# A change to a kernel

A Trainium2 kernel in Tile. Each change is traced through the code before it is run; then its result is given, and at the end why.

## The inputs

From the reference program:

~~~python
D_MODEL = 1024
BATCH = 1
SEQ = 512
DEPTH = 2
MIX_WIDTH = D_MODEL
N_GROUPS = 4
GROUP_WIDTH = MIX_WIDTH // N_GROUPS
EPS = 1e-6
ROPE_THETA = 10000.0
MLA_HEADS = 4
MLA_NOPE = 64
MLA_ROPE = 32
MLA_V = GROUP_WIDTH // MLA_HEADS
MLA_Q_LORA = 256
MLA_KV_LORA = 128
ATTN_BLOCK = 128
SG_HEADS = 4
SG_CHUNK = 128
SG_HALF = GROUP_WIDTH
HG_HEADS = 4
HG_KEY = 128
HG_VAL = GROUP_WIDTH // HG_HEADS
HG_CHUNK = 64
RET_HEADS = 4
RET_QK = 64
RET_V = GROUP_WIDTH // RET_HEADS
RET_CHUNK = 128
D_FF = 2816
PLE_DIM = 256
IN_SPLITS = (MLA_Q_LORA, MLA_KV_LORA, MLA_ROPE,
             SG_HALF, SG_HALF,
             HG_HEADS * HG_KEY, HG_HEADS * HG_KEY, HG_HEADS * HG_VAL, HG_HEADS * HG_VAL,
             RET_HEADS * RET_QK, RET_HEADS * RET_QK, RET_HEADS * RET_V, RET_HEADS * RET_V)
IN_WIDTH = sum(IN_SPLITS)
kernel_name = 'hybrid_parallel_mla_sgu_hgrn2_retention_macaron'
_first_inputs = setup_inputs
_narrow_inputs = setup_inputs
~~~

The reference program's inputs, by name, type and shape:

~~~text
x: float32 [1, 512, 1024]
p: float32 [2, 1, 512, 256]
positions: int32 [1, 512]
ffn1_norm: float32 [2, 1024]
ffn1_w_gate: float32 [2, 1024, 2816]
ffn1_w_up: float32 [2, 1024, 2816]
ffn1_w_down: float32 [2, 2816, 1024]
mix_norm: float32 [2, 1024]
w_in: float32 [2, 1024, 3488]
mla_q_norm: float32 [2, 256]
mla_w_uq: float32 [2, 256, 384]
mla_kv_norm: float32 [2, 128]
mla_w_ukv: float32 [2, 128, 512]
sg_ln: float32 [2, 256]
sg_w_s: float32 [2, 4, 128, 128]
sg_b_s: float32 [2, 4, 128]
hg_lb_logits: float32 [2, 512]
hg_norm: float32 [2, 256]
ret_norm: float32 [2, 256]
w_out: float32 [2, 1024, 1024]
ffn2_norm: float32 [2, 1024]
ffn2_w_gate: float32 [2, 1024, 2816]
ffn2_w_up: float32 [2, 1024, 2816]
ffn2_w_down: float32 [2, 2816, 1024]
ple_norm: float32 [2, 1024]
ple_w_proj: float32 [2, 256, 1024]
ple_w_gate: float32 [2, 1024, 1024]
final_norm: float32 [1024]
~~~

## The kernel

This version passes the check below.

~~~python
import math
from contextlib import ExitStack
import numpy as np
import concourse.bass as bass
import concourse.tile as tile
from concourse import mybir
from concourse._compat import with_exitstack
F32 = mybir.dt.float32
F32R = mybir.dt.float32r
BF16 = mybir.dt.bfloat16
I32 = mybir.dt.int32
U8 = mybir.dt.uint8
AF = mybir.ActivationFunctionType
ALU = mybir.AluOpType
AX = mybir.AxisListType
P = 128
D = 1024
T = 512
L = 2
FF = 2816
KD = D // P
NF = FF // P
NFH = NF // 2
NB = T // P
PLE = 256
EPS = 1e-6
HS = 4
HV = 64
RET_QK = 64
RET_CHUNK = 128
MLA_SCALE = (64 + 32) ** -0.5
MAGIC = 12582912.0
TWO_PI = 2.0 * math.pi
C1 = 6.28125
C2 = float(np.float32(math.floor((TWO_PI - C1) * 2**20) / 2**20))
C3 = float(np.float32(TWO_PI - C1 - C2))
PI_LO = float(np.nextafter(np.float32(math.pi), np.float32(0.0)))
V_MIX, V_FFN1, V_FFN2, V_PLE, V_FINAL = 1, 0, 2, 3, 8
C_MLA = 9 * KD
C_LB = C_MLA + 3 * L
C_HG = C_LB + 4 * L
C_RET = C_HG + 2 * L
NCOL = C_RET + 2 * L
PARTS = (8, 7, 7)
WB = 1024
K_ID, K_CAUS, K_D32, K_TOP = 7, 7 + P, 7 + 2 * P, 7 + 2 * P + 32
K_NEG, K_LEV = K_TOP, K_TOP + P
K_ALL = K_LEV + 5 * 32
@with_exitstack
def trunk(ctx, tc, xT, pT, pos, wgu, wdn, winT, winN, wout, wpg, wpp, wmla,
          sgw, sgb, vecs, rows, cst, dec, out):
    nc = tc.nc
    pe, act, dve, pool = nc.tensor, nc.scalar, nc.vector, nc.gpsimd
    cp = ctx.enter_context(tc.tile_pool(name="const", bufs=1))
    hp = ctx.enter_context(tc.tile_pool(name="resid", bufs=1))
    up = ctx.enter_context(tc.tile_pool(name="units", bufs=1))
    wp = ctx.enter_context(tc.tile_pool(name="weights", bufs=1))
    tp = ctx.enter_context(tc.tile_pool(name="temps", bufs=1))
    sp = ctx.enter_context(tc.tile_pool(name="small", bufs=1))
    pp = ctx.enter_context(tc.tile_pool(name="psum", bufs=1, space=bass.MemoryType.PSUM))
    uid = [0]
    def nm(s):
        uid[0] += 1
        return f"{s}{uid[0]}"
    def unit(dt=F32, shape=(P, 2, T), name="u"):
        return up.tile(list(shape), dt, tag="u", bufs=24, name=nm(name))
    def t2(shape=(P, T), dt=F32, name="t"):
        return tp.tile(list(shape), dt, tag="t", bufs=6, name=nm(name))
    def stile(name="st"):
        return tp.tile([P, 10, P], F32, tag="st", bufs=4, name=nm(name))
    def small(cols, name="s"):
        return sp.tile([P, cols], F32, tag="s", bufs=10, name=nm(name))
    def dense(name="d"):
        return pp.tile([P, T], F32, tag="d", bufs=4, name=nm(name))
    def mps(name="m"):
        return pp.tile([P, T], F32, tag="m", bufs=4, name=nm(name))
    urgent = lambda: tc.high_priority(offset=6000)
    h = [hp.tile([P, T], F32, name=f"h{k}") for k in range(KD)]
    vec = cp.tile([P, NCOL], F32, name="vec")
    cs = cp.tile([P, K_TOP], F32, name="cs")
    ident = cs[:, K_ID:K_ID + P]
    caus = cs[:, K_CAUS:K_CAUS + P]
    mk = cp.tile([P, 5, 32], U8, name="mk")
    onesr = cp.tile([P, P], F32R, name="onesr")
    pool.memset(onesr.bitcast(F32), 1.0)
    blk = cp.tile([P, P], F32, name="blk")
    pool.memset(blk, 0.0)
    for p0 in (0, HV):
        pool.memset(blk[p0:p0 + HV, p0:p0 + HV], 1.0 / HV)
    idb = cp.tile([P, P], BF16, name="idb")
    negb = cp.tile([P, P], BF16, name="negb")
    def gain(i, k):
        return vec[:, i * KD + k:i * KD + k + 1]
    def load(src, cols=WB):
        raw = wp.tile([P, WB], F32, tag="raw", bufs=2, name=nm("wr"))
        nc.sync.dma_start(out=raw[:, :cols], in_=src)
        return raw
    def parts(raw, cols=WB, keep=False):
        if keep:
            hi, lo = (unit(F32R, (P, WB), name="wk") for _ in range(2))
        else:
            hi = wp.tile([P, WB], F32R, tag="whi", bufs=3, name=nm("wh"))
            lo = wp.tile([P, WB], F32R, tag="wlo", bufs=3, name=nm("wl"))
        act.copy(hi[:, :cols], raw[:, :cols])
        dve.tensor_tensor(lo[:, :cols], raw[:, :cols], hi[:, :cols].bitcast(F32), op=ALU.subtract)
        return hi, lo
    def weights(src, cols=WB, keep=False):
        with urgent():
            return parts(load(src, cols), cols, keep)
    def mm3(o, a, b, start, stop):
        i = pe.matmul(o, lhsT=a[0], rhs=b[0], start=start, stop=False)
        pe.matmul(o, lhsT=a[0], rhs=b[1], start=False, stop=False)
        pe.matmul(o, lhsT=a[1], rhs=b[0], start=False, stop=stop)
        return i
    def after(i, earlier):
        tc.add_manual_dep(getattr(i, "ins", i), getattr(earlier, "ins", earlier).name,
                          mybir.DependencyInfo(mybir.DependencyClass.NoSync, mybir.DependencyReason.SCHED_ONLY),
                          reason="slots in turn")
    def inturn(i, earlier):
        if earlier is not None:
            after(i, earlier)
        return i
    def wpart(w, c0, n=P):
        return w[0][:, c0:c0 + n], w[1][:, c0:c0 + n]
    def xpart(x, c0=0, n=T):
        return x[:, 0, c0:c0 + n], x[:, 1, c0:c0 + n]
    def split(src, g=None, name="x"):
        x = unit(F32R, name=name)
        if g is None:
            act.copy(x[:, 0], src)
            dve.tensor_tensor(x[:, 1], src, x[:, 0].bitcast(F32), op=ALU.subtract)
        else:
            act.activation(x[:, 0], src, AF.Copy, scale=g)
            dve.scalar_tensor_tensor(x[:, 1], src, g, x[:, 0].bitcast(F32), op0=ALU.mult, op1=ALU.subtract)
        return x
    def rsqrt(src, n):
        v, r, t = small(n), small(n), small(n)
        dve.tensor_scalar(v, src, EPS, None, op0=ALU.add)
        return newton(v, r, t)
    def newton(v, r, t):
        dve.tensor_scalar(r.bitcast(I32), v.bitcast(I32), -0.5, 1597463007.0, op0=ALU.mult, op1=ALU.add)
        for _ in range(3):
            newton_step(v, r, t)
        return r
    def newton_step(v, r, t):
        dve.tensor_tensor(t, r, r, op=ALU.mult)
        dve.scalar_tensor_tensor(t, t, -0.5, v, op0=ALU.mult, op1=ALU.mult)
        dve.scalar_tensor_tensor(r, t, 1.5, r, op0=ALU.add, op1=ALU.mult)
    def row_rsqrt(acc, n, last=None, v=None):
        a = [t2(dt=F32R, name="ac") for _ in range(2)]
        act.copy(a[0], acc)
        dve.tensor_tensor(a[1], acc, a[0].bitcast(F32), op=ALU.subtract)
        q = mps("ms")
        for i in range(2):
            pe.matmul(q, lhsT=onesr, rhs=a[i], start=i == 0, stop=i == 1)
        return ln_rsqrt(q, n, tp.tile([P, T], F32, tag="r", bufs=3, name=nm("r")), last,
                        v is not None and (v, t2(name="rt")))
    def ln_rsqrt(q, n, r, last=None, vt=None):
        v, t = vt or (t2(name="rv"), t2(name="rt"))
        dve.tensor_scalar(v, q, 1.0 / n, EPS, op0=ALU.mult, op1=ALU.add)
        i = act.preload_act_table_set("natural_log_exp_and_others")
        if last is not None:
            after(i, last)
        after(act.activation(t, v, AF.Ln), i)
        after(act.activation(r, t, AF.Exp, scale=-0.5), i)
        newton_step(v, r, t)
        return r
    def columns(r, tag):
        q = mps("rc")
        for i in range(NB):
            pe.transpose(q[:, i * P:(i + 1) * P], r[:, i * P:(i + 1) * P], ident)
        c = sp.tile([P, NB], F32, tag=tag, bufs=1, name=nm(tag))
        dve.tensor_copy(c, q[:, 0:T:P])
        return c
    class Norm:
        def __init__(self, gi):
            self.gi = gi
            self.x = [None] * KD
            self.acc = None
        def add(self, k):
            self.x[k] = split(h[k], gain(self.gi, k))
            self.square(k)
        def square(self, k):
            if self.acc is None:
                self.acc = tp.tile([P, T], F32, tag="acc", bufs=1, name=nm("acc"))
                act.activation(self.acc, h[k], AF.Square)
            else:
                sq = t2(name="sq")
                self.last = act.activation(sq, h[k], AF.Square)
                dve.tensor_tensor(self.acc, self.acc, sq, op=ALU.add)
        def scale(self, cols=False):
            with urgent():
                if not cols:
                    self.r = row_rsqrt(self.acc, D, self.last)
                    return self.r
                self.vx = tp.tile([P, T], F32, tag="vx", bufs=1, name=nm("vx"))
                self.r = row_rsqrt(self.acc, D, self.last, v=self.vx)
                c = columns(self.r, "rc")
                c2 = sp.tile([P, NB], F32, tag="rc2", bufs=1, name=nm("rc2"))
                dve.tensor_tensor(c2, c, c, op=ALU.mult)
                self.rc = [c, c2]
            return self.r
    def ffn(idx, norm, done, first=None, nextw=None, hook=None):
        x = norm.x
        r = norm.scale()
        rh = tp.tile([P, T], F32, tag="r", bufs=3, name=nm("rh"))
        act.mul(rh, r, 0.5)
        f0 = 0
        for n in PARTS:
            hid = []
            for f in range(f0, f0 + n):
                ps = []
                for m in range(2):
                    if first:
                        ps.append(first.pop(0))
                        continue
                    w = nextw.pop(0) if nextw else weights(wgu[idx, f, m])
                    o = dense("gu")
                    for k in range(KD):
                        mm3(o, wpart(w, k * P), xpart(x[k]), k == 0, k == KD - 1)
                    ps.append(o)
                g = t2(name="g")
                dve.tensor_tensor(g, ps[0], r, op=ALU.mult)
                act.activation(g, g, AF.Silu)
                dve.tensor_tensor(g, g, ps[1], op=ALU.mult)
                hid.append(split(g, name="hid"))
                if f == 4 and hook is not None:
                    hook()
            for m in range(KD):
                w = weights(wdn[idx, m, :, f0 * P:(f0 + n) * P], n * P)
                o = dense("dn")
                for f in range(n):
                    mm3(o, wpart(w, f * P), xpart(hid[f]), f == 0, f == n - 1)
                t = t2(name="dn")
                dve.tensor_tensor(t, o, rh, op=ALU.mult)
                dve.tensor_tensor(h[m], h[m], t, op=ALU.add)
                if f0 + n == NF:
                    done(m)
            f0 += n
    tabs = {}
    def tables():
        pin = t2((P, T), I32, name="pin")
        posf = tp.tile([P, T], F32, tag="r", bufs=3, name="posf")
        nc.scalar.dma_start(out=pin, in_=pos)
        dve.tensor_copy(posf, pin)
        def sine(dst, inv, phase, turn):
            a, n = t2(name="ang"), t2(name="turn")
            dve.tensor_scalar(a, posf, inv, None, op0=ALU.mult)
            dve.tensor_scalar(n, a, 1.0 / TWO_PI, turn, op0=ALU.mult, op1=ALU.add)
            dve.tensor_scalar(n, n, MAGIC, None, op0=ALU.add)
            dve.tensor_scalar(n, n, MAGIC, None, op0=ALU.subtract)
            for c in (C1, C2, C3):
                dve.scalar_tensor_tensor(a, n, -c, a, op0=ALU.mult, op1=ALU.add)
            dve.tensor_scalar(a, a, phase, PI_LO, op0=ALU.add, op1=ALU.min)
            dve.tensor_scalar(a, a, -PI_LO, None, op0=ALU.max)
            act.activation(dst, a, AF.Sin)
        tm = cp.tile([P, T], F32, name="tabM")
        sine(tm, cs[:, 0:1], cs[:, 1:2], cs[:, 2:3])
        dve.tensor_scalar(tm, tm, cs[:, 3:4], None, op0=ALU.mult)
        pool.memset(tm[0:64], 1.0)
        tabs["m"] = tm
        co, si = t2(name="co"), t2(name="si")
        sine(co, cs[:, 4:5], cs[:, 5:6], cs[:, 6:7])
        sine(si, cs[:, 4:5], 0.0, 0.0)
        for j, s in enumerate("qk"):
            dt_ = t2(name="dec")
            nc.scalar.dma_start(out=dt_, in_=dec[j])
            for nme, src in (("c", co), ("s", si)):
                tb = cp.tile([P, T], F32, name=f"tab{nme}{s}")
                dve.tensor_tensor(tb, src, dt_, op=ALU.mult)
                tabs[nme + s] = tb
        ms = t2((P, K_ALL - K_TOP), name="masks")
        nc.scalar.dma_start(out=ms, in_=cst[:, K_TOP:K_ALL])
        dve.tensor_copy(mk.rearrange("p a b -> p (a b)"), ms[:, K_LEV - K_TOP:])
        act.copy(idb, ident)
        act.copy(negb, ms[:, 0:P])
    def values_out(st, diag, v, hh):
        o = mps("ov")
        for j in range(NB):
            c0 = j * P
            for e in range(2):
                vj = v(j)[:, (hh + e) * HV:(hh + e + 1) * HV]
                oe = o[e * HV:(e + 1) * HV]
                end = pe.matmul(oe[:, c0:c0 + P], lhsT=vj, rhs=diag(e, j), start=j == 0, stop=j == NB - 1)
            if j < NB - 1:
                b0 = (0, 3, 5)[j]
                for e in range(2):
                    vj = v(j)[:, (hh + e) * HV:(hh + e + 1) * HV]
                    oe = o[e * HV:(e + 1) * HV]
                    pe.matmul(oe[:, c0 + P:T], lhsT=vj, rhs=st[e][:, 4 + b0:4 + b0 + NB - 1 - j],
                              start=False, stop=False)
        return o, end
    def group_norm(os, vx, gates, gcol):
        y, v, t = unit(name="y"), unit(name="gv"), unit(name="gt")
        for c in range(2):
            act.copy(y[:, c], os[c])
            last = act.activation(t[:, c], os[c], AF.Square)
            q = mps("gq")
            pe.matmul(q, lhsT=blk, rhs=t[:, c], start=True, stop=True)
            dve.scalar_tensor_tensor(v[:, c], vx, EPS, q, op0=ALU.mult, op1=ALU.add)
        rr = unit(name="gr")
        i = act.preload_act_table_set("natural_log_exp_and_others")
        after(i, last)
        after(act.activation(t, v, AF.Ln), i)
        after(act.activation(rr, t, AF.Exp, scale=-0.5), i)
        newton_step(v, rr, t)
        res = []
        dve.tensor_tensor(y, y, gates, op=ALU.mult)
        for c in range(2):
            dve.scalar_tensor_tensor(y[:, c], y[:, c], vec[:, gcol + c:gcol + c + 1], rr[:, c], op0=ALU.mult, op1=ALU.mult)
            res.append(split(y[:, c], name="yT"))
        return res
    def mixers(l, norm, done):
        x = norm.x
        r = norm.scale(True)
        rc = norm.rc
        def tsteps(j):
            w = weights(winT[l, j])
            o = dense("z")
            for k in range(KD):
                i = mm3(o, wpart(w, k * P), xpart(x[k]), k == 0, k == KD - 1)
                if k % 4 == 3:
                    yield i
            return o
        def tchunk(j):
            g = tsteps(j)
            while True:
                try:
                    next(g)
                except StopIteration as e:
                    return e.value
        def scaled(dst, j):
            o = tchunk(j)
            with urgent():
                dve.tensor_tensor(dst, o, r, op=ALU.mult)
        def natural(j, evac):
            os = [dense("n") for _ in range(NB)]
            for b in range(4):
                w = weights(winN[l, 4 * j + b])
                for i in range(NB):
                    for e in range(2):
                        k = 2 * b + e
                        m = mm3(os[i], xpart(x[k], i * P, P), wpart(w, e * T, T), k == 0, k == KD - 1)
                    if i % 2:
                        yield m
            with urgent():
                for i in range(NB):
                    evac(i, os[i])
        def nat_tile(name):
            a = [unit(name=name) for _ in range(2)]
            return lambda i: a[i // 2][:, i % 2]
        lbv = vec[:, C_LB:]
        if l:
            m_, e0, e1 = small(4), small(4), small(4)
            l0, l1 = lbv[:, 0:4], lbv[:, 4:8]
            dve.tensor_tensor(m_, l0, l1, op=ALU.max)
            dve.tensor_tensor(e0, l0, m_, op=ALU.subtract)
            dve.tensor_tensor(e1, l1, m_, op=ALU.subtract)
            act.activation(e0, e0, AF.Exp)
            act.activation(e1, e1, AF.Exp)
            dve.tensor_tensor(m_, e0, e1, op=ALU.add)
            dve.reciprocal(m_, m_)
            lb = sp.tile([P, 4], F32, tag="lb", bufs=1, name="lb")
            dve.tensor_tensor(e0, e0, m_, op=ALU.mult)
            dve.tensor_tensor(e1, e1, m_, op=ALU.mult)
            dve.tensor_tensor(lb, e0, e1, op=ALU.add)
            dve.tensor_tensor(lb, lb, e0, op=ALU.subtract)
            lbm1 = sp.tile([P, 4], F32, tag="lbm1", bufs=1, name="lbm1")
            dve.tensor_scalar(lbm1, lb, -1.0, None, op0=ALU.add)
        def hgrn_gates(b):
            q, kk, ff = unit(name="q"), unit(name="k"), unit(name="f")
            for e in range(2):
                hh = 2 * b + e
                k_, f_ = kk[:, e], ff[:, e]
                scaled(k_, 4 * b + e)
                act.activation(f_, k_, AF.Relu, scale=-1.0)
                i = act.activation(k_, k_, AF.Relu)
                ea, eb, s_ = t2(name="ea"), t2(name="eb"), t2(name="es")
                if e == 0:
                    t = act.preload_act_table_set("natural_log_exp_and_others")
                    after(t, i)
                    i = t
                after(act.activation(ea, f_, AF.Exp, scale=-1.0), i)
                after(act.activation(eb, k_, AF.Exp, scale=-1.0), i)
                dve.tensor_tensor(s_, ea, eb, op=ALU.add)
                act.activation(f_, s_, AF.Ln)
                act.activation(f_, f_, AF.Exp, scale=-1.0)
                dve.tensor_tensor(s_, s_, f_, op=ALU.mult)
                dve.scalar_tensor_tensor(s_, s_, 2.0, f_, op0=ALU.subtract, op1=ALU.mult)
                if l:
                    dve.scalar_tensor_tensor(ea, eb, lb[:, hh:hh + 1], ea, op0=ALU.mult, op1=ALU.add)
                    dve.scalar_tensor_tensor(k_, eb, lbm1[:, hh:hh + 1], s_, op0=ALU.mult, op1=ALU.mult)
                else:
                    dve.scalar_tensor_tensor(k_, eb, -1.0, s_, op0=ALU.mult, op1=ALU.mult)
                dve.scalar_tensor_tensor(f_, ea, -1.0, s_, op0=ALU.mult, op1=ALU.mult)
                o = tchunk(4 * b + 2 + e)
                with urgent():
                    act.copy(q[:, e], o)
            return q, kk, ff
        class Hgrn:
            def __init__(self, b, q, kk, ff, wait):
                self.b, self.q, self.k = b, q, kk
                self.st = stile("hst")[:, 0:8].rearrange("p (e j) t -> p e (j t)", e=2)
                pool.memset(self.st, 0.0)
                self.sc = tp.tile([P, 8, 32], F32, tag="sc", bufs=2, name=nm("sc"))
                dve.tensor_tensor(self.sc, self.near(wait),
                                  cs[:, K_D32:K_D32 + 32].unsqueeze(1).to_broadcast([P, 8, 32]), op=ALU.mult)
                dve.tensor_tensor(q, q, ff, op=ALU.mult)
                self.d = ff.rearrange("p e t -> p (e t)")
                self.d2 = stile("hd").rearrange("p a t -> p (a t)")
                self.at = 0
            def near(self, wait):
                o = mps("nr")
                for e in range(2):
                    for j in range(NB):
                        for g in range(4):
                            s_ = slice(j * P + 32 * g, j * P + 32 * g + 32)
                            n = (e * NB + j) * 32
                            inturn(pe.matmul(o[32 * g:32 * g + 32, n:n + 32], lhsT=self.k[:, e, s_],
                                             rhs=self.q[:, e, s_], start=True, stop=True), wait)
                            wait = None
                return o[:, 0:256].rearrange("p (n t) -> p n t", n=8)
            def stv(self, e):
                return self.st[:, e].rearrange("p (j t) -> p j t", j=NB)
            def level(self, lev, wait):
                w = 1 << lev
                q, k, st = self.q, self.k, self.st
                if lev < 5:
                    dve.copy_predicated(self.sc, mk[:, lev].unsqueeze(1).to_broadcast([P, 8, 32]), self.near(wait))
                elif lev == 5:
                    o = mps("lv")
                    for e in range(2):
                        for j in range(NB):
                            for g in range(2):
                                a0, n = j * P + 64 * g, (e * NB + j) * 32
                                inturn(pe.matmul(o[64 * g:64 * g + 32, n:n + 32], lhsT=k[:, e, a0:a0 + 32],
                                                 rhs=q[:, e, a0 + 32:a0 + 64], start=True, stop=True), wait)
                                wait = None
                    for e in range(2):
                        for g in range(2):
                            act.copy(self.stv(e)[64 * g:64 * g + 32, :, 64 * g + 32:64 * g + 64],
                                     o[64 * g:64 * g + 32, e * P:(e + 1) * P].rearrange("p (j t) -> p j t", j=NB))
                else:
                    o = mps("lv")
                    for e in range(2):
                        for j in range(NB):
                            a0, n = j * P, (e * NB + j) * 64
                            inturn(pe.matmul(o[0:64, n:n + 64], lhsT=k[:, e, a0:a0 + 64],
                                             rhs=q[:, e, a0 + 64:a0 + P], start=True, stop=True), wait)
                            wait = None
                    for e in range(2):
                        act.copy(self.stv(e)[0:64, :, 64:P],
                                 o[0:64, e * 256:(e + 1) * 256].rearrange("p (j t) -> p j t", j=NB))
                n = T // w
                d = self.d.rearrange("p (n s) -> p n s", s=2)
                def view(z, side):
                    return z.rearrange("p e (n s w) -> p (e n) s w", s=2, w=w)[:, :, side, :]
                dve.tensor_tensor(view(q, 1), view(q, 1), d[:, :, 0:1].to_broadcast([P, n, w]), op=ALU.mult)
                dve.tensor_tensor(view(k, 0), view(k, 0), d[:, :, 1:2].to_broadcast([P, n, w]), op=ALU.mult)
                nxt = self.d2[:, self.at:self.at + n]
                dve.tensor_tensor(nxt.unsqueeze(2), d[:, :, 0:1], d[:, :, 1:2], op=ALU.mult)
                self.d, self.at = nxt, self.at + n
            def out(self, v):
                b, q, k = self.b, self.q, self.k
                for e in range(2):
                    for g in range(4):
                        p0 = 32 * g
                        act.copy(self.stv(e)[p0:p0 + 32, :, p0:p0 + 32], self.sc[p0:p0 + 32, e * NB:(e + 1) * NB])
                kt = unit(name="kt")
                for e in range(2):
                    o = mps("kt")
                    for j in range(NB - 1):
                        pe.transpose(o[:, j * P:(j + 1) * P], k[:, e, j * P:(j + 1) * P], ident)
                    act.copy(kt[:, e, 0:384], o[:, 0:384])
                kv = mps("kv")[:, 0:384].rearrange("p (e j d) -> p e j d", e=2, j=3)
                for e in range(2):
                    for j in range(NB - 1):
                        pe.matmul(kv[:, e, j], lhsT=kt[:, e, j * P:(j + 1) * P],
                                  rhs=v(j)[:, (2 * b + e) * HV:(2 * b + e + 1) * HV], start=True, stop=True)
                s = t2((P, 2, 3, HV), name="hs")
                dve.tensor_copy(s[:, :, 0], kv[:, :, 0])
                for j in range(1, NB - 1):
                    for e in range(2):
                        dve.scalar_tensor_tensor(s[:, e, j], s[:, e, j - 1], self.d[:, e * NB + j:e * NB + j + 1],
                                                 kv[:, e, j], op0=ALU.mult, op1=ALU.add)
                o = mps("ov")
                for j in range(NB):
                    c = slice(j * P, (j + 1) * P)
                    for e in range(2):
                        hh = 2 * b + e
                        end = pe.matmul(o[e * HV:(e + 1) * HV, c], lhsT=v(j)[:, hh * HV:(hh + 1) * HV],
                                        rhs=self.st[:, e, c], start=j == 0, stop=False)
                for j in range(1, NB):
                    c = slice(j * P, (j + 1) * P)
                    for e in range(2):
                        end = pe.matmul(o[e * HV:(e + 1) * HV, c], lhsT=s[:, e, j - 1], rhs=q[:, e, c],
                                        start=False, stop=j == NB - 1)
                return o, end
        def ret_rot(j, s):
            tb = [tabs["c" + s], tabs["s" + s]]
            oa = yield from tsteps(12 + 2 * j)
            ob = yield from tsteps(13 + 2 * j)
            u = unit(name="rot")
            with urgent():
                t = t2(name="ro")
                dve.tensor_tensor(u[:, 0], oa, tb[0], op=ALU.mult)
                dve.tensor_tensor(t, ob, tb[1], op=ALU.mult)
                dve.tensor_tensor(u[:, 0], u[:, 0], t, op=ALU.subtract)
                t = t2(name="ro")
                dve.tensor_tensor(u[:, 1], oa, tb[1], op=ALU.mult)
                dve.tensor_tensor(t, ob, tb[0], op=ALU.mult)
                dve.tensor_tensor(u[:, 1], u[:, 1], t, op=ALU.add)
            hd = unit(name="rh")
            for hh in range(HS):
                for e in range(2):
                    p0 = 64 * (hh % 2) + 32 * e
                    nc.gpsimd.dma_start(out=hd[p0:p0 + 32, hh // 2], in_=u[32 * hh:32 * hh + 32, e])
            rot.append(hd)
        def ret_scores(kq, kk):
            st = stile("rst")
            o = mps("rd").rearrange("p (j t) -> p j t", j=NB)
            for j in range(NB):
                s_ = slice(j * P, (j + 1) * P)
                pe.matmul(o[:, j], lhsT=kk[:, s_], rhs=kq[:, s_], start=True, stop=True)
            dve.tensor_tensor(st[:, 0:4], o, caus.unsqueeze(1).to_broadcast([P, NB, P]), op=ALU.mult)
            o = mps("ro")
            pe.matmul(o[:, 0:384], lhsT=kk[:, 0:P], rhs=kq[:, P:T], start=True, stop=True)
            act.copy(st[:, 4:7], o[:, 0:384].rearrange("p (j t) -> p j t", j=3))
            o = mps("ro")
            pe.matmul(o[:, 0:256], lhsT=kk[:, P:2 * P], rhs=kq[:, 256:T], start=True, stop=True)
            pe.matmul(o[:, 256:384], lhsT=kk[:, 256:384], rhs=kq[:, 384:T], start=True, stop=True)
            act.copy(st[:, 7:10], o[:, 0:384].rearrange("p (j t) -> p j t", j=3))
            return st
        hg = [hgrn_gates(b) for b in range(2)]
        g0 = C_MLA + l * 3
        lat, rot = {}, []
        def latents():
            cqx = []
            acc = tp.tile([P, T], F32, tag="acc", bufs=1, name=nm("acc"))
            for e in range(2):
                o = yield from tsteps(10 + e)
                with urgent():
                    cqx.append(split(o, vec[:, g0 + e:g0 + e + 1]))
                    if e == 0:
                        act.activation(acc, o, AF.Square)
                    else:
                        sq = t2(name="sq")
                        act.activation(sq, o, AF.Square)
                        dve.tensor_tensor(acc, acc, sq, op=ALU.add)
            o = yield from tsteps(8)
            with urgent():
                ckx = split(o, vec[:, g0 + 2:g0 + 3])
                sq = t2(name="sq")
                act.activation(sq, o, AF.Square)
                v, t, rr = unit(name="lv"), unit(name="lt"), unit(name="lr")
                for e, (a, n) in enumerate(((acc, 256), (sq, P))):
                    q = mps("ms")
                    pe.matmul(q, lhsT=onesr.bitcast(F32), rhs=a, start=True, stop=True)
                    dve.tensor_scalar(t[:, e], q, 1.0 / n, None, op0=ALU.mult)
                    dve.scalar_tensor_tensor(v[:, e], norm.vx, EPS, t[:, e], op0=ALU.mult, op1=ALU.add)
                act.activation(t, v, AF.Ln)
                act.activation(rr, t, AF.Exp, scale=-0.5)
                newton_step(v, rr, t)
                rkv = rr[:, 1]
                tabq = t[:, 0]
                dve.scalar_tensor_tensor(tabq, rr[:, 0], MLA_SCALE, tabs["m"], op0=ALU.mult, op1=ALU.mult)
                rkvc = columns(rkv, "rkvc")
            op_ = yield from tsteps(9)
            with urgent():
                tr = t2(name="tr")
                dve.tensor_tensor(tr[64:P], tabs["m"][64:P], r[64:P], op=ALU.mult)
                ta, tb = t2(name="ka"), t2(name="kb")
                dve.tensor_tensor(ta[64:96], op_[64:96], tr[64:96], op=ALU.mult)
                dve.tensor_tensor(tb[64:96], op_[96:128], tr[96:128], op=ALU.mult)
                krot = t2(name="krot")
                dve.tensor_tensor(krot[64:96], ta[64:96], tb[64:96], op=ALU.add)
                dve.tensor_tensor(krot[96:128], ta[64:96], tb[64:96], op=ALU.add)
            lat.update(cq=cqx, ck=ckx, rkv=rkv, tabq=tabq, rkvc=rkvc, krot=krot)
        V = nat_tile("v")
        def ev_v(i, o):
            act.activation(V(i)[:, 0:256], o[:, 0:256], AF.Copy, scale=rc[0][:, i:i + 1])
            act.activation(V(i)[:, 256:512], o[:, 256:512], AF.Copy, scale=rc[1][:, i:i + 1])
        def values():
            yield from natural(0, ev_v)
            for i in range(NB):
                vr = V(i)[:, 256:512].rearrange("p (g d) -> p g d", d=HV)
                mu = small(HS)
                dve.tensor_reduce(out=mu, in_=vr, axis=AX.X, op=ALU.add)
                dve.tensor_scalar(mu, mu, 1.0 / HV, None, op0=ALU.mult)
                dve.tensor_tensor(vr, vr, mu.unsqueeze(2).to_broadcast([P, HS, HV]), op=ALU.subtract)
        def dense_steps():
            yield from latents()
            yield from values()
            yield from ret_rot(0, "q")
            yield from ret_rot(1, "k")
        hgs, todo = [], []
        for lev in range(7):
            todo += [(lev, 0), (lev, 1)]
        for n, i in enumerate(dense_steps()):
            if n < 2:
                continue
            if n == 2:
                hgs = [Hgrn(b, *hg[b], i) for b in range(2)]
            while todo and (14 - len(todo)) * 1.4 + 2 <= n:
                lev, b = todo.pop(0)
                hgs[b].level(lev, i)
        oc = []
        for g in hgs:
            o, hg_end = g.out(V)
            oc.append(o)
        rq_, rk_ = rot
        cqx, ckx, rkv, tabq, rkvc, krot = (lat[n] for n in ("cq", "ck", "rkv", "tabq", "rkvc", "krot"))
        wq = weights(wmla[l, :, 0:1024])
        wkv = weights(wmla[l, :, 1024:1536], 512)
        qh, kh = [], []
        for b in range(2):
            qt, kt = unit(name="qh"), unit(name="kh")
            for e in range(2):
                hh = 2 * b + e
                o = dense("uq")
                for k in range(2):
                    mm3(o, wpart(wq, (k * HS + hh) * P), xpart(cqx[k]), k == 0, k == 1)
                with urgent():
                    dve.tensor_tensor(qt[:, e], o, tabq, op=ALU.mult)
            o = dense("uk")
            mm3(o, wpart(wkv, b * P), xpart(ckx), True, True)
            with urgent():
                for e in range(2):
                    p0 = 64 * e
                    dve.tensor_tensor(kt[0:64, e], o[p0:p0 + 64], rkv[p0:p0 + 64], op=ALU.mult)
                act.copy(kt[64:P], krot[64:P].unsqueeze(1).to_broadcast([64, 2, T]))
            qh += [qt[:, 0], qt[:, 1]]
            kh += [kt[:, 0], kt[:, 1]]
        va = unit(shape=(P, NB, 256), name="va")
        for i in range(NB):
            o = dense("uv")
            mm3(o[:, 0:256], xpart(ckx, i * P, P), wpart(wkv, 256, 256), True, True)
            with urgent():
                act.activation(va[:, i], o[:, 0:256], AF.Copy, scale=rkvc[:, i:i + 1])
        yTa = []
        for b in range(2):
            pts = []
            for e in range(2):
                hh = 2 * b + e
                pr, ls = stile("pr"), small(NB, "ls")
                rl = small(NB, "rl")
                for i in range(NB):
                    n = (i + 1) * P
                    a0 = i * (i + 1) // 2
                    o = mps("sc")
                    pe.matmul(o[:, :n], lhsT=qh[hh][:, i * P:n], rhs=kh[hh][:, 0:n], start=True, stop=False)
                    pe.matmul(o[:, i * P:n], lhsT=idb, rhs=negb, start=False, stop=True)
                    mx = small(1, "mx")
                    dve.tensor_reduce(out=mx, in_=o[:, :n], axis=AX.X, op=ALU.max, negate=True)
                    pi = pr[:, a0:a0 + i + 1].rearrange("p j t -> p (j t)")
                    exp_end = act.activation(pi, o[:, :n], AF.Exp, bias=mx, accum_out=ls[:, i:i + 1])
                    dve.reciprocal(rl[:, i:i + 1], ls[:, i:i + 1])
                    dve.tensor_scalar(pi, pi, rl[:, i:i + 1], None, op0=ALU.mult)
                pt = stile("pt")
                for j in range(NB):
                    b0 = (0, 4, 7, 9)[j]
                    o = mps("pt")
                    for i in range(j, NB):
                        a0 = i * (i + 1) // 2
                        pe.transpose(o[:, (i - j) * P:(i - j + 1) * P], pr[:, a0 + j], ident)
                    act.copy(pt[:, b0:b0 + NB - j], o[:, :(NB - j) * P].rearrange("p (j t) -> p j t", t=P))
                pts.append(pt)
            o = mps("oa")
            for j in range(NB):
                b0 = (0, 4, 7, 9)[j]
                for e in range(2):
                    hh = 2 * b + e
                    mla_end = pe.matmul(o[e * HV:(e + 1) * HV, j * P:T], lhsT=va[:, j, hh * HV:(hh + 1) * HV],
                              rhs=pts[e][:, b0:b0 + NB - j], start=j == 0, stop=j == NB - 1)
            yTa.append(split(o, name="yT"))
        G = {}
        for m in (1, 0):
            G[m] = unit(name="g")
            for e in range(2):
                scaled(G[m][:, e], 16 + 2 * m + e)
                after(act.activation(G[m][:, e], G[m][:, e], AF.Silu), exp_end)
        od = []
        for b in range(2):
            st = [ret_scores(rq_[64 * e:64 * e + 64, b], rk_[64 * e:64 * e + 64, b]) for e in range(2)]
            od.append(values_out(st, lambda e, j, st=st: st[e][:, j], V, 4 + 2 * b)[0])
        yTd = group_norm(od, norm.vx, G[1], C_RET + 2 * l)
        UV = nat_tile("uv")
        def ev_uv(i, o):
            act.activation(UV(i), o, AF.Gelu, scale=rc[0][:, i:i + 1])
        for _ in natural(1, ev_uv):
            pass
        rw = t2((P, 256), name="rows")
        nc.scalar.dma_start(out=rw, in_=rows[l])
        ws = tp.tile([P, HS, P], F32, tag="ws", bufs=1, name=nm("ws"))
        after(nc.scalar.dma_start(out=ws, in_=sgw[l]), mla_end)
        bs = sp.tile([P, HS], F32, tag="bs", bufs=1, name=nm("bs"))
        nc.scalar.dma_start(out=bs, in_=sgb[l])
        dve.tensor_tensor(ws, ws, caus.unsqueeze(1).to_broadcast([P, HS, P]), op=ALU.mult)
        vn = unit(shape=(P, NB, 256), name="vn")
        mv = small(8)
        for i in range(NB):
            st6 = small(6)
            dve.bn_stats(out=st6, in_=UV(i)[:, 256:512])
            dve.bn_aggr(out=mv[:, 2 * i:2 * i + 2], in_=st6)
        rs = rsqrt(mv[:, 1:8:2], NB)
        for i in range(NB):
            dve.tensor_scalar(vn[:, i], UV(i)[:, 256:512], mv[:, 2 * i:2 * i + 1], rs[:, i:i + 1],
                              op0=ALU.subtract, op1=ALU.mult)
        dve.tensor_tensor(vn, vn, rw.unsqueeze(1).to_broadcast([P, NB, 256]), op=ALU.mult)
        yb = unit(shape=(P, NB, 256), name="yb")
        for g in range(2):
            o = mps("sg").rearrange("p (e i d) -> p e i d", e=2, i=NB)
            for e in range(2):
                hh = 2 * g + e
                pe.matmul(o[:, e], lhsT=ws[:, hh], rhs=vn[:, :, hh * HV:(hh + 1) * HV], start=True, stop=True)
            for e in range(2):
                hh = 2 * g + e
                for i in range(NB):
                    dve.scalar_tensor_tensor(yb[:, i, hh * HV:(hh + 1) * HV], o[:, e, i], bs[:, hh:hh + 1],
                                             UV(i)[:, hh * HV:(hh + 1) * HV], op0=ALU.add, op1=ALU.mult)
        yTb = []
        for c in range(2):
            o = mps("yT")
            for i in range(NB):
                pe.transpose(o[:, i * P:(i + 1) * P], yb[:, i, c * P:(c + 1) * P], ident)
            yTb.append(split(o, name="yT"))
        yTc = group_norm(oc, norm.vx, G[0], C_HG + 2 * l)
        yT = yTa + yTb + yTc + yTd
        for m in range(KD):
            w = weights(wout[l, m])
            o = dense("y")
            order = (0, 1, 2, 3, 6, 7, 4, 5)
            for n, k in enumerate(order):
                mm3(o, wpart(w, k * P), xpart(yT[k]), n == 0, n == KD - 1)
            dve.tensor_tensor(h[m], h[m], o, op=ALU.add)
            done(m)
    def ple(l, norm, done):
        x = norm.x
        px = []
        with urgent():
            for k in range(2):
                pr = t2(name="p")
                nc.sync.dma_start(out=pr, in_=pT[l, :, k, :])
                px.append(split(pr, name="px"))
        r = norm.scale()
        def chunk(m, w, wpj, c0=0, n=T):
            c = slice(c0, c0 + n)
            oj, o = dense("pp"), dense("pg")
            for s in (1, 0) if m == 0 else (0, 1):
                if s == 0:
                    for k in range(2):
                        mm3(oj[:, :n], wpart(wpj, (m % 4 * 2 + k) * P), xpart(px[k], c0, n), k == 0, k == 1)
                else:
                    for k in range(KD):
                        mm3(o[:, :n], wpart(w, k * P), xpart(x[k], c0, n), k == 0, k == KD - 1)
            g = t2((P, n), name="pg")
            i = dve.tensor_tensor(g, o[:, :n], r[:, c], op=ALU.mult)
            act.activation(g, g, AF.Sigmoid)
            dve.tensor_tensor(g, g, oj[:, :n], op=ALU.mult)
            dve.tensor_tensor(h[m][:, c], h[m][:, c], g, op=ALU.add)
            return i
        if done is not None:
            for m in range(KD):
                if m % 4 == 0:
                    wpj = weights(wpp[l, :, m // 4 * WB:(m // 4 + 1) * WB])
                chunk(m, weights(wpg[l, m]), wpj)
                done(m)
            return
        wpj = weights(wpp[l, :, 0:WB])
        acc = tp.tile([P, T], F32, tag="acc", bufs=1, name="accf")
        for m in range(KD // 2):
            chunk(m, weights(wpg[l, m]), wpj)
            if m == 0:
                act.activation(acc, h[m], AF.Square)
            else:
                sq = t2(name="sq")
                act.activation(sq, h[m], AF.Square)
                dve.tensor_tensor(acc, acc, sq, op=ALU.add)
        wpj = weights(wpp[l, :, WB:2 * WB], keep=True)
        ws = [weights(wpg[l, m], keep=True) for m in range(KD // 2, KD)]
        n = T // 2
        tail = []
        f = onesr.bitcast(F32)
        def mean(c, sq):
            q = mps("ms")[:, :n]
            pe.matmul(q, lhsT=f, rhs=acc[:, c], start=True, stop=False)
            pe.matmul(q, lhsT=f, rhs=sq, start=False, stop=True)
            tail.append((c, q))
        for c0 in (0, n):
            c = slice(c0, c0 + n)
            for m in range(KD // 2, KD):
                last = chunk(m, ws[m - KD // 2], wpj, c0, n)
                if c0 and m == KD // 2:
                    mean(*half)
                sq = t2((P, n), name="sq")
                i = act.activation(sq, h[m][:, c], AF.Square)
                if m < KD - 1:
                    dve.tensor_tensor(acc[:, c], acc[:, c], sq, op=ALU.add)
            half = c, sq
        mean(*half)
        for c, q in tail:
            rows_ = unit(shape=(P, 4, n), name="rf")
            s, v, t = (rows_[:, e] for e in range(3))
            if c.start:
                ln_rsqrt(q, D, s, i, (v, t))
            else:
                dve.tensor_scalar(v, q, 1.0 / D, EPS, op0=ALU.mult, op1=ALU.add)
                newton(v, s, t)
            for k in range(0, KD, 2):
                o = unit(shape=(P, 2, n), name="fin")
                for e in range(2):
                    i_ = dve.scalar_tensor_tensor(o[:, e], h[k + e][:, c], gain(V_FINAL, k + e), s, op0=ALU.mult, op1=ALU.mult)
                    if k >= KD // 2:
                        after(i_, last)
                (nc.sync, nc.scalar)[k // 2 % 2].dma_start(out=out[:, k:k + 2, c], in_=o)
    norm = Norm(V_FFN1)
    nc.scalar.dma_start(out=vec, in_=vecs)
    warm = small(1)
    act.copy(warm, onesr[:, 0:1].bitcast(F32))
    o = dense("warm")
    wide = onesr.bitcast(BF16)
    for _ in range(20):
        pe.matmul(o[:, 0:2 * P], lhsT=wide[:, 0:P], rhs=wide, start=True, stop=True)
    raw, hi, lo = [], [], []
    for m in range(2):
        raw.append(wp.tile([P, WB], F32, tag="raw", bufs=2, name=f"wr0{m}"))
        hi.append(wp.tile([P, WB], F32R, tag="whi", bufs=3, name=f"wh0{m}"))
        lo.append(wp.tile([P, WB], F32R, tag="wlo", bufs=3, name=f"wl0{m}"))
    first = [dense("gu") for _ in range(2)]
    prev = None
    for k in range(KD):
        prev = inturn(nc.sync.dma_start(out=h[k], in_=xT[:, k, :]), prev)
        norm.x[k] = split(h[k], gain(V_FFN1, k))
        for m in range(2):
            if k % 2 == 0:
                c = slice(k * P, (k + 2) * P)
                prev = inturn(nc.sync.dma_start(out=raw[m][:, c], in_=wgu[0, 0, m, :, c]), prev)
                act.copy(hi[m][:, c], raw[m][:, c])
                dve.tensor_tensor(lo[m][:, c], raw[m][:, c], hi[m][:, c].bitcast(F32), op=ALU.subtract)
            mm3(first[m], wpart((hi[m], lo[m]), k * P), xpart(norm.x[k]), k == 0, k == KD - 1)
    nextw = []
    with urgent():
        for m in range(2):
            w = unit(shape=(P, WB), name="wr")
            hi = wp.tile([P, WB], F32R, tag="whi", bufs=3, name=f"wh1{m}")
            lo = wp.tile([P, WB], F32R, tag="wlo", bufs=3, name=f"wl1{m}")
            for k in range(0, KD, 4):
                c = slice(k * P, (k + 4) * P)
                prev = inturn(nc.sync.dma_start(out=w[:, c], in_=wgu[0, 1, m, :, c]), prev)
                i = act.copy(hi[:, c], w[:, c])
                dve.tensor_tensor(lo[:, c], w[:, c], hi[:, c].bitcast(F32), op=ALU.subtract)
                if m == 0:
                    split_end = i
            nextw.append((hi, lo))
    for k in range(KD):
        norm.square(k)
        if k == 5:
            after(norm.last, split_end)
    inturn(nc.sync.dma_start(out=cs, in_=cst[:, 0:K_TOP]), prev)
    for l in range(L):
        nxt = Norm(4 * l + V_MIX)
        ffn(2 * l, norm, nxt.add, first, nextw, tables if l == 0 else None)
        norm, nxt = nxt, Norm(4 * l + V_FFN2)
        mixers(l, norm, nxt.add)
        norm, nxt = nxt, Norm(4 * l + V_PLE)
        ffn(2 * l + 1, norm, nxt.add)
        last = l == L - 1
        if last:
            ple(l, nxt, None)
        else:
            norm, nxt = nxt, Norm(4 * (l + 1) + V_FFN1)
            ple(l, norm, nxt.add)
            norm = nxt
def _shape_constants():
    f = np.float32
    cst = np.zeros((P, K_ALL), f)
    inv16 = (10000.0 ** (-np.arange(0, 32, 2, dtype=f) / f(32))).astype(f)
    inv32 = (10000.0 ** (-np.arange(0, 64, 2, dtype=f) / f(64))).astype(f)
    p = np.arange(P)
    cst[64:, 0] = inv16[p[64:] % 16]
    cst[64:96, 1] = math.pi / 2
    cst[64:96, 2] = 0.25
    cst[:, 3] = 1.0
    cst[96:112, 3] = -1.0
    cst[:, 4] = inv32[p % 32]
    cst[:, 5] = math.pi / 2
    cst[:, 6] = 0.25
    cst[:, K_ID:K_ID + P] = np.eye(P)
    cst[:, K_CAUS:K_CAUS + P] = p[None, :] >= p[:, None]
    cst[:, K_NEG:K_NEG + P] = np.where(p[None, :] <= p[:, None], 0.0, -1e30)
    s, t = p[:, None] % 32, np.arange(32)[None, :]
    cst[:, K_D32:K_D32 + 32] = s == t
    for lev in range(5):
        w = 1 << lev
        cst[:, K_LEV + 32 * lev:K_LEV + 32 * lev + 32] = (s // (2 * w) == t // (2 * w)) & (s % (2 * w) < w) & (t % (2 * w) >= w)
    gam = np.log1p(-np.exp2(-(5.0 + np.arange(HS))))[p // 32]
    t = np.arange(T) - T // 2
    dec = np.stack([np.exp(gam[:, None] * t), np.exp(-gam[:, None] * t) * RET_QK**-0.5]).astype(f)
    return cst, dec
def _layout(i):
    a = {k: np.asarray(v) for k, v in i.items()}
    con = np.ascontiguousarray
    r = {}
    r["xT"] = con(a["x"][0].T.reshape(KD, P, T).transpose(1, 0, 2))
    r["pT"] = con(a["p"][:, 0].transpose(0, 2, 1).reshape(L, 2, P, T).transpose(0, 2, 1, 3))
    r["pos"] = con(np.broadcast_to(a["positions"][0][None], (P, T)))
    def cols(w, n):
        return w.reshape(L, -1, P, n, P).transpose(0, 3, 2, 1, 4).reshape(L, n, P, -1)
    g = [np.stack([cols(a[f"ffn{n}_w_gate"], NF), cols(a[f"ffn{n}_w_up"], NF)], axis=2) for n in (1, 2)]
    r["wgu"] = con(np.stack(g, axis=1).reshape(2 * L, NF, 2, P, WB))
    r["wdn"] = con(np.stack([cols(a["ffn1_w_down"], KD), cols(a["ffn2_w_down"], KD)], axis=1).reshape(2 * L, KD, P, NF * P))
    w = a["w_in"]
    o = np.cumsum([0, 256, 128, 32, 256, 256, 512, 512, 256, 256, 256, 256, 256, 256])
    CQ, CKV, KPE, ZU, ZV, HQ, HF, HI, HG, RQ, RK, RV, RG = o[:-1]
    n = np.arange
    pe = KPE + n(32)
    sw = KPE + (n(32) + 16) % 32
    half = lambda b, e: (b + 64 * n(HS)[:, None] + 32 * e + n(32)[None, :]).ravel()
    hd = lambda b, j: b + j * P + n(P)
    ch = []
    for b in range(2):
        ch += [hd(HF, 2 * b), hd(HF, 2 * b + 1), hd(HQ, 2 * b), hd(HQ, 2 * b + 1)]
    ch += [hd(CKV, 0), np.concatenate([pe, sw, pe, sw]), hd(CQ, 0), hd(CQ, 1),
           half(RQ, 0), half(RQ, 1), half(RK, 0), half(RK, 1), hd(HG, 0), hd(HG, 1), hd(RG, 0), hd(RG, 1)]
    r["winT"] = con(cols(w[:, :, np.concatenate(ch)], len(ch)))
    nat = np.concatenate([n(256) + c for c in (HI, RV, ZU, ZV)])
    wn = w[:, :, nat].reshape(L, 4, 2, P, 2, T)
    r["winN"] = con(wn.transpose(0, 4, 1, 3, 2, 5).reshape(L, 8, P, WB))
    r["wout"], r["wpg"] = con(cols(a["w_out"], KD)), con(cols(a["ple_w_gate"], KD))
    r["wpp"] = con(a["ple_w_proj"].reshape(L, 2, P, KD, P).transpose(0, 2, 3, 1, 4).reshape(L, P, 2048))
    qc = np.concatenate([96 * hh + np.concatenate([n(96), 64 + (n(32) + 16) % 32]) for hh in range(HS)])
    uq = a["mla_w_uq"][:, :, qc].reshape(L, 2, P, HS * P).transpose(0, 2, 1, 3).reshape(L, P, 1024)
    kv = a["mla_w_ukv"].reshape(L, P, HS, 2, 64).transpose(0, 1, 3, 2, 4).reshape(L, P, 512)
    r["wmla"] = con(np.concatenate([uq, kv], axis=2))
    r["sgw"] = con(a["sg_w_s"].transpose(0, 3, 1, 2))
    r["sgb"] = con(a["sg_b_s"].transpose(0, 2, 1))
    col = lambda v: v.reshape(-1, P).T
    vs = []
    for l in range(L):
        vs += [col(a[k][l]) for k in ("ffn1_norm", "mix_norm", "ffn2_norm", "ple_norm")]
    vs.append(col(a["final_norm"]))
    for l in range(L):
        vs += [col(a["mla_q_norm"][l]), col(a["mla_kv_norm"][l])]
    for k in ("hg_lb_logits", "hg_norm", "ret_norm"):
        vs += [col(a[k][l]) for l in range(L)]
    r["vecs"] = con(np.concatenate(vs, axis=1))
    r["rows"] = con(np.broadcast_to(a["sg_ln"][:, None], (L, P, 256)))
    r["cst"], r["dec"] = _shape_constants()
    return r
_ORDER = ["xT", "pT", "pos", "wgu", "wdn", "winT", "winN", "wout", "wpg", "wpp", "wmla",
          "sgw", "sgb", "vecs", "rows", "cst", "dec"]
def kernel(**inputs):
    import concourse.bacc as _bacc
    from concourse.bass_utils import run_bass_kernel_spmd as _run
    nc = _bacc.Bacc("TRN2", target_bir_lowering=False, num_devices=1)
    laid = _layout(inputs)
    arrays, args = {}, []
    for name in _ORDER:
        a = laid[name]
        arrays[f"in_{name}"] = a
        args.append(nc.dram_tensor(f"in_{name}", a.shape, mybir.dt.from_np(a.dtype), kind="ExternalInput").ap())
    args.append(nc.dram_tensor("out_h", (P, KD, T), F32, kind="ExternalOutput").ap())
    with tile.TileContext(nc) as tc:
        trunk(tc, *args)
    r = _run(nc, [arrays], core_ids=[0])
    got = r.results[0]["out_h"]
    return np.ascontiguousarray(got.transpose(1, 0, 2).reshape(D, T).T)[None]
~~~

## The check

Each version is built for the chip and then run in the instruction-level simulator with its race detector on. The run must end, and the outputs must be finite and agree with the reference within bounds. A version can fail by a data race, a semaphore race, a deadlock, NaN or inf, wrong values, a read of memory that it has not written, or a refusal by the build. The simulator fills memory that was never written with NaN and refuses most reads of bytes that still belong to an earlier tile. Tile gives a tile its slot at its first write; tiles of one tag take their slots in the order in which the code first writes them, while other ready work may be reordered; a deadlock over slots is found when the kernel is built.

## Change 1, to the kernel above

~~~diff
--- before.py
+++ after.py
@@ -290,7 +290,7 @@
                     pe.matmul(oe[:, c0 + P:T], lhsT=vj, rhs=st[e][:, 4 + b0:4 + b0 + NB - 1 - j],
                               start=False, stop=False)
         return o, end
-    def group_norm(os, vx, gates, gcol):
+    def group_norm(os, vx, gcol):
         y, v, t = unit(name="y"), unit(name="gv"), unit(name="gt")
         for c in range(2):
             act.copy(y[:, c], os[c])
@@ -304,12 +304,12 @@
         after(act.activation(t, v, AF.Ln), i)
         after(act.activation(rr, t, AF.Exp, scale=-0.5), i)
         newton_step(v, rr, t)
-        res = []
-        dve.tensor_tensor(y, y, gates, op=ALU.mult)
         for c in range(2):
             dve.scalar_tensor_tensor(y[:, c], y[:, c], vec[:, gcol + c:gcol + c + 1], rr[:, c], op0=ALU.mult, op1=ALU.mult)
-            res.append(split(y[:, c], name="yT"))
-        return res
+        return y
+    def gated(y, gates):
+        dve.tensor_tensor(y, y, gates, op=ALU.mult)
+        return [split(y[:, c], name="yT") for c in range(2)]
     def mixers(l, norm, done):
         x = norm.x
         r = norm.scale(True)
@@ -608,6 +608,7 @@
         for g in hgs:
             o, hg_end = g.out(V)
             oc.append(o)
+        yc = group_norm(oc, norm.vx, C_HG + 2 * l)
         rq_, rk_ = rot
         cqx, ckx, rkv, tabq, rkvc, krot = (lat[n] for n in ("cq", "ck", "rkv", "tabq", "rkvc", "krot"))
         wq = weights(wmla[l, :, 0:1024])
@@ -673,22 +674,19 @@
                     mla_end = pe.matmul(o[e * HV:(e + 1) * HV, j * P:T], lhsT=va[:, j, hh * HV:(hh + 1) * HV],
                               rhs=pts[e][:, b0:b0 + NB - j], start=j == 0, stop=j == NB - 1)
             yTa.append(split(o, name="yT"))
-        G = {}
-        for m in (1, 0):
-            G[m] = unit(name="g")
-            for e in range(2):
-                scaled(G[m][:, e], 16 + 2 * m + e)
-                after(act.activation(G[m][:, e], G[m][:, e], AF.Silu), exp_end)
+        UV = nat_tile("uv")
+        def ev_uv(i, o):
+            act.activation(UV(i), o, AF.Copy, scale=rc[0][:, i:i + 1])
+        for _ in natural(1, ev_uv):
+            pass
+        for i in range(NB):
+            gelu_end = act.activation(UV(i), UV(i), AF.Gelu)
+            after(gelu_end, exp_end)
         od = []
         for b in range(2):
             st = [ret_scores(rq_[64 * e:64 * e + 64, b], rk_[64 * e:64 * e + 64, b]) for e in range(2)]
             od.append(values_out(st, lambda e, j, st=st: st[e][:, j], V, 4 + 2 * b)[0])
-        yTd = group_norm(od, norm.vx, G[1], C_RET + 2 * l)
-        UV = nat_tile("uv")
-        def ev_uv(i, o):
-            act.activation(UV(i), o, AF.Gelu, scale=rc[0][:, i:i + 1])
-        for _ in natural(1, ev_uv):
-            pass
+        yd = group_norm(od, norm.vx, C_RET + 2 * l)
         rw = t2((P, 256), name="rows")
         nc.scalar.dma_start(out=rw, in_=rows[l])
         ws = tp.tile([P, HS, P], F32, tag="ws", bufs=1, name=nm("ws"))
@@ -724,7 +722,13 @@
             for i in range(NB):
                 pe.transpose(o[:, i * P:(i + 1) * P], yb[:, i, c * P:(c + 1) * P], ident)
             yTb.append(split(o, name="yT"))
-        yTc = group_norm(oc, norm.vx, G[0], C_HG + 2 * l)
+        G = {}
+        for m in (1, 0):
+            G[m] = unit(name="g")
+            for e in range(2):
+                scaled(G[m][:, e], 16 + 2 * m + e)
+                after(act.activation(G[m][:, e], G[m][:, e], AF.Silu), gelu_end)
+        yTd, yTc = gated(yd, G[1]), gated(yc, G[0])
         yT = yTa + yTb + yTc + yTd
         for m in range(KD):
             w = weights(wout[l, m])
~~~

### Trace

1. The diff, hunk by hunk.
 - `group_norm(os, vx, gcol)` loses the gates. It now returns its "u" tile `y`, and it no longer multiplies by gates or calls `split`.
 - New `gated(y, gates)` holds the in-place multiply and two `split` calls (two "u" tiles).
 - `yc = group_norm(oc, norm.vx, C_HG + 2 * l)` moves to just after the `g.out(V)` loop. It touches PSUM tag "m" and four "u" tiles.
 - The G block leaves its place after attention. `natural(1, ev_uv)` takes that place, with `AF.Copy` evacuation and then an in-place Gelu ordered after `exp_end`.
 - `yd = group_norm(od, ...)` replaces `yTd`, and the old UV block goes.
 - The G block is now after `yTb`, with Silu ordered after `gelu_end`, followed by `gated` for both branches.

2. Names and definitions. `gated` is defined in `trunk` beside `group_norm`, so `mixers` sees it. `oc` is filled by `oc.append(o)` before `yc`. `norm.vx` is written in `norm.scale(True)` at the top of `mixers`. `gelu_end` is bound by the loop over `range(NB)` well before the Silu uses it, and `exp_end` is bound in the attention loop before the Gelu. `G`, `yd` and `yc` are all bound before `gated`. No name is read early.

3. Arithmetic of the gating. Before: (copy × gate) × gain × rr. After: (copy × gain × rr) × gate, the same product in another order, with differences at fp32 rounding. Is each gate on its own branch? `scaled(G[m][:, e], 16 + 2 * m + e)`: m = 0 gives chunks 16 and 17, m = 1 gives 18 and 19. `_layout` appends `hd(HG, 0), hd(HG, 1), hd(RG, 0), hd(RG, 1)` as the last four of 20 chunks, so G[0] is HG and G[1] is RG. `gated(yd, G[1]), gated(yc, G[0])` assigns to `yTd, yTc`: retention takes RG and HGRN takes HG. `yT = yTa + yTb + yTc + yTd` is unchanged. The gains keep `C_HG` for `oc` and `C_RET` for `od`.

4. UV arithmetic. Old: Gelu(scale·o). New: `act.activation(UV(i), o, AF.Copy, scale=rc[0][:, i:i + 1])`, then `act.activation(UV(i), UV(i), AF.Gelu)`. By the Trainium skill's ScalarE page the function is applied to scale·in + bias, so the two-step form gives the same value through an fp32 tile. `ev_v` already uses Copy with a [P,1] scale from PSUM to SBUF. The in-place Gelu is elementwise over [P,512] with identical input and output patterns. Could `bn_stats` or `yb` read the pre-Gelu value? Both are traced after the Gelu loop, so Tile's RAW tracking on the UV tile puts them behind it. The Copy-to-Gelu dependency on ACT is tracked in the same way.

5. Manual edges. `after(gelu_end, exp_end)` runs for each i, and all of these are ACT instructions with the earlier one traced earlier. `after(..., gelu_end)` on the Silu uses the last Gelu (i = 3), again ACT to ACT and forward. In the moved `group_norm`, `after(i, last)` orders the table preload after the Square, and Ln and Exp follow the preload. Every edge points backward in trace order, so no cycle comes from edges alone. If another function lands between a preload and its Ln, the printed code does not show how tables are inserted. The skill says that a compiler pass loads a set before each activation that needs one.

6. Does "u" (24 slots) still admit the new lifetimes? The main suspicion is that `x` (8 units) now lives until G's matmuls at the end. Count in trace order:
 - After levels and rotations: x 8, q and k 4 (`ff` is dead after level 0, when `self.d` becomes `d2`), cqx 2, ckx 1, `lt` and `lr` 2, V 2, rot 2 = 21. `kt` for b = 0 makes 22. Both q/k pairs then die, leaving 17.
 - Moved `group_norm(oc)`: y, gt, gv, gr = 21, then 18 with only `yc` kept.
 - qh/kh for both b: 22, the peak. Then cqx, `lt` and `lr` die: 17, with ckx still live. `va` makes 18, and ckx dies: 17.
 - yTa 2: at most 19. After qh, kh and va die: x 8 + V 2 + rot 2 + yc 1 + yTa 2 = 15.
 - UV 2: 17. `group_norm(od)` adds 4: 21 even with V and rot still counted. Then x 8, yc, yd, yTa 2, UV 2 = 14.
 - vn and yb: 16. yTb 2: at most 18. UV and vn die: x 8, yc, yd, yTa 2, yTb 2 = 14 without yb.
 - G 2: 16. Four `split` tiles: 20, and x, G, yc and yd die.
 - `done(m)` adds 8 new x tiles beside yT 8: 16.
 The peak is 22 of 24, so in trace order every tile finds a slot. As tiles of one tag are first written in code order, the earliest unfinished instruction can always proceed.

7. PSUM "m" (4 slots). In `g.out` for b = 1: ov(0) is held, kt and kt are copied out, then kv and ov(1) follow, so at most 4 with releases. Moved norm: ov(0), ov(1) and two gq = 4. Each gq dies at `dve.scalar_tensor_tensor(v[:, c], vx, EPS, q, ...)`, which needs no later "m" tile, and ov dies at copy and Square. Attention then starts with none held, where oc once kept two. For retention: od 2 + gq 2 = 4. No shortage.

8. PSUM "d" (4 slots). `natural(1)` takes four at once, after the `uv` tiles that the va copies release. Do its evacuations wait on `exp_end`? Only the Gelu does; `ev_uv` is a free Copy. The banks are therefore released without attention. G's four chunks and then `y` follow singly.

9. Other tags. "t": `group_norm` uses no t2. `rw` is allocated before `vn` and dies at the `vn` multiply, and G uses no t2. "r": mixers' `r` now lives until the last G chunk. The next allocation is the next ffn's `r` and then `rh`, three slots in all. "vx", "rc" and "acc" have one slot each. Their next writers are the next layer's `scale(True)` for the first two and `done` for "acc", all traced after the last reads here. "st" and "s" are untouched by the move. Weight tags rotate, with `parts` consumed by the following matmuls.

10. New operand legality. `dve.tensor_tensor(y, y, gates)` has two SBUF fp32 [P,2,T] inputs starting at partition 0, the same quadrant, so the skill's hang condition on two SBUF inputs does not apply. `split(y[:, c])` reads SBUF fp32. No GpSimd instruction touches PSUM in the new code.

11. Unwritten reads. `y` is written for both c before `gated`. `gv`, `gt` and `gr` are filled for both halves before use as whole tiles. ov is covered on both column tiles: e = 0 writes partitions 0–63 and e = 1 writes 64–127, for all four j. It is read by ACT only after the matmuls tracked on it.

12. Weighing. The riskiest new access is the long hold on `x` read by `scaled(G[m][:, e], 16 + 2 * m + e)` with `yc` and `yd` live as well. The count in step 6 peaks at 22 of 24 and closes it. PSUM pressure falls, each gate matches its branch, and the Gelu is ordered before its readers. No fault was found, so the forecast is a pass. What remains open is table loading and scheduling detail not in the printed lines.

Verdict before the run: it passes the check (chance of passing: 90 in 100).

### Result

The version passed the check. It also gave the right result on a Trainium2 chip.

## Why change 1 passed

A near version deadlocked:

~~~text
DeadlockException: Deadlock detected!
Tile bs1890_12326 (needed by I-12327, InstDMACopy from kernel.py::693) is waiting for a slot of tag 'bs' of pool 'small' (bufs=1); all of that tag's slots are held by bs683_4607.
Tile sg694_4644 (needed by I-4645, InstMatmult from kernel.py::711) is waiting for a slot of tag 'm' of pool 'psum' (bufs=4); all of that tag's slots are held by ov549_3998, ov555_4045, ov671_4545, ov680_4588.
Tile y737_4880 (needed by I-4881, InstMatmult from kernel.py::111) is waiting for a slot of tag 'd' of pool 'psum' (bufs=4); all of that tag's slots are held by z704_4689, z708_4722, z713_4756, z717_4789.
[cut]
~~~

From that version to this one:

~~~diff
--- before.py
+++ after.py
@@ -291,5 +291,5 @@
                               start=False, stop=False)
         return o, end
-    def group_norm(os, vx, gates, gcol):
+    def group_norm(os, vx, gcol):
         y, v, t = unit(name="y"), unit(name="gv"), unit(name="gt")
         for c in range(2):
@@ -305,10 +305,10 @@
         after(act.activation(rr, t, AF.Exp, scale=-0.5), i)
         newton_step(v, rr, t)
-        res = []
-        dve.tensor_tensor(y, y, gates, op=ALU.mult)
         for c in range(2):
             dve.scalar_tensor_tensor(y[:, c], y[:, c], vec[:, gcol + c:gcol + c + 1], rr[:, c], op0=ALU.mult, op1=ALU.mult)
-            res.append(split(y[:, c], name="yT"))
-        return res
+        return y
+    def gated(y, gates):
+        dve.tensor_tensor(y, y, gates, op=ALU.mult)
+        return [split(y[:, c], name="yT") for c in range(2)]
     def mixers(l, norm, done):
         x = norm.x
@@ -609,4 +609,5 @@
             o, hg_end = g.out(V)
             oc.append(o)
+        yc = group_norm(oc, norm.vx, C_HG + 2 * l)
         rq_, rk_ = rot
         cqx, ckx, rkv, tabq, rkvc, krot = (lat[n] for n in ("cq", "ck", "rkv", "tabq", "rkvc", "krot"))
@@ -686,4 +687,5 @@
             st = [ret_scores(rq_[64 * e:64 * e + 64, b], rk_[64 * e:64 * e + 64, b]) for e in range(2)]
             od.append(values_out(st, lambda e, j, st=st: st[e][:, j], V, 4 + 2 * b)[0])
+        yd = group_norm(od, norm.vx, C_RET + 2 * l)
         rw = t2((P, 256), name="rows")
         nc.scalar.dma_start(out=rw, in_=rows[l])
@@ -727,6 +729,5 @@
                 scaled(G[m][:, e], 16 + 2 * m + e)
                 after(act.activation(G[m][:, e], G[m][:, e], AF.Silu), gelu_end)
-        yTd = group_norm(od, norm.vx, G[1], C_RET + 2 * l)
-        yTc = group_norm(oc, norm.vx, G[0], C_HG + 2 * l)
+        yTd, yTc = gated(yd, G[1]), gated(yc, G[0])
         yT = yTa + yTb + yTc + yTd
         for m in range(KD):
~~~

The place most likely to break is PSUM tag "m", which has 4 slots: `bufs=4`. In the near version both `group_norm` calls come last, so two `oc` tiles and two `od` tiles are still unread when `o = mps("sg")` is needed. The message says exactly this: sg694_4644 waits while ov549, ov555, ov671 and ov680 hold every "m" slot.

Their readers, `act.copy(y[:, c], os[c])` and the Square, write "u" tiles. These are first written after `yb`, and `yb` needs `sg`, so the cycle closes. The other two lines likely follow from it: bs683 is read by the `yb` instruction, and the four z tiles feed G, also a later "u" tile.

In the passing version `yc = group_norm(oc, ...)` directly after `oc.append(o)` and `yd = group_norm(od, ...)` before `rw` empty those tiles before `sg`. Dropping the gates from `group_norm` makes this possible, since G comes later; `gated` applies it. The kernel before the change called `group_norm(od, ...)` before `sg`, leaving only the two `oc` tiles held.

The deciding rule, slots given at first write in code order per tag, comes from the check's text; the slot holders come from the message.

The trace in hindsight. The forecast was right. Step 7 decided it: "Attention then starts with none held, where oc once kept two", and 2 od + 2 gq fit 4 slots. It did not count "m" at `sg`, where none of the ov tiles is still needed. Step 12 named the `x` hold instead as the riskiest access.

Step 6 is false at "Then cqx, `lt` and `lr` die: 17": 22 − 4 = 18. Then `va` gives 19, not 18, ckx leaves 18, not 17, and yTa at most 20, not 19. The peak of 22 of 24 stands.

Step 8 is false at "The banks are therefore released without attention": `ev_uv` first writes the "u" tiles of `UV`, which take their slots after `yTa` in code order, and `yTa` needs attention. No cycle follows, since attention after the `va` copies takes no "d" tile.

The pass settles, for this build and these inputs, the scheduling doubt of step 12; the chip run also gave the right result.

To carry over. When a change moves the reader of PSUM accumulators past other users of the same pool tag, count the tiles still unread at each later first write, and check whether the reader's own output tile waits its turn behind that user.
